# A change to a kernel

A Trainium2 kernel in Tile. Each change is traced through the code before it is run; then its result is given, and at the end why.

## The inputs

From the reference program:

~~~python
D_MODEL = 1024
BATCH = 1
SEQ = 2048
DEPTH = 1
DEC_BATCH = 8
DEC_SEQ = 8
PAST_LEN = 16384
PAGE_SIZE = 128
N_META = 16
D_CONV = D_MODEL
CONV_W = 31
D_POOL = D_MODEL
POOL_WINDOWS = (2, 4, 8, 16)
N_POOL_GROUPS = len(POOL_WINDOWS)
POOL_GC = D_POOL // N_POOL_GROUPS
POOL_MAX = max(POOL_WINDOWS)
D_FF = ((8 * D_MODEL // 3 + 127) // 128) * 128
FFN_CONV_W = 3
D_IN = 2 * D_CONV + D_POOL + 2 * D_MODEL
EPS = 1e-6
kernel_name = "hybrid_conformer_pool_convffn_decoder_step"
_first_inputs = setup_inputs
_narrow_inputs = setup_inputs
~~~

The reference program's inputs, by name, type and shape:

~~~text
x_prompt: float32 [1, 2048, 1024]
x_sample: float32 [8, 8, 1024]
state_conv: float32 [1, 8, 30, 1024]
state_pool: float32 [1, 8, 15, 1024]
state_ffn: float32 [1, 8, 2, 5632]
meta_tokens: float32 [16, 1024]
norm1_g: float32 [1, 1024]
w_in: float32 [1, 1024, 5120]
conv_dw: float32 [1, 31, 1024]
conv_b: float32 [1, 1024]
ln_g: float32 [1, 1024]
ln_b: float32 [1, 1024]
w_conv_out: float32 [1, 1024, 1024]
w_pool: float32 [1, 4, 256, 256]
pool_scale: float32 [1, 1024]
w_out: float32 [1, 1024, 1024]
norm2_g: float32 [1, 1024]
w_up: float32 [1, 1024, 5632]
ffn_dw: float32 [1, 3, 5632]
w_down: float32 [1, 2816, 1024]
final_g: float32 [1024]
~~~

## The kernel

This version passes the check below. Parts that the changes do not touch are left out, as marked.

~~~python
import sys
from contextlib import ExitStack
import concourse.bass as bass
import concourse.tile as tile
from concourse import mybir
from concourse._compat import with_exitstack
F32 = mybir.dt.float32
F32R = mybir.dt.float32r
I32 = mybir.dt.int32
AF = mybir.ActivationFunctionType
ALU = mybir.AluOpType
P = 128
D = 1024
KC = D // P
F = 2816
FC = F // P
CW = 31
HC = CW - 1
WINS = (2, 4, 8, 16)
HP = 15
NS = 8
TS = 8
NSAMP = NS * TS
N_META = 16
SEQ = 2048
NP_ALL = N_META + SEQ
EPS = 1e-6
MAGIC = float(0x5F3759DF)
NBLK = 3
SBLK = 2
TOT = NP_ALL + NSAMP
_W = TOT // NBLK // 4 * 4
WIDTHS = [_W + 4 * (i >= NBLK - (TOT - NBLK * _W) // 4) for i in range(NBLK)]
assert sum(WIDTHS) == TOT and all(w % 4 == 0 for w in WIDTHS)
COL0 = [sum(WIDTHS[:i]) for i in range(NBLK)]
NPB = [w - (NSAMP if i == SBLK else 0) for i, w in enumerate(WIDTHS)]
WMAX = max(WIDTHS)
O_N1, O_N2, O_FG, O_CB, O_LG, O_LB, O_PS, O_DW = 0, 8, 16, 24, 32, 40, 48, 56
O_FD = O_DW + KC * CW
O_IC = O_FD + 2 * FC * 3
O_ID = O_IC + 4 * 16
NCST = O_ID + P
S_SLOTS = 52
S_COLS = max(HC + WMAX, WMAX + 2)
W_BUFS = 4
RAW_BUFS = 2
F_GROUPS = (6, 6, 5, 5)
LEAD = 4
SURE = 2
MARGIN = 1.0
LATE = 110.0
AHEAD = 4
RESERVE = 3
SLACK = 0.0
CRIT = -20000.0
Q0 = 4
Q1 = 2
QB = (0, 2)
MID = 1
PRE = True
OWN = 2
POOL_ORDER = (1, 0, 3, 2)
BOTH, FIRST, SECOND = (0, 1), (0,), (1,)
SPLIT = (FIRST, SECOND)
class Pace:
    def __init__(self):
        self.free = dict(pe=0.0, dve=0.0, act=0.0, pool=0.0, dma=0.0)
        self.log = {}
        self.ring = {}
    @staticmethod
    def span(ap):
        return ap.offset, ap.offset + 1 + sum((n - 1) * s for s, n in ap.ap[1:])
    def over(self, ap):
        lo, hi = self.span(ap)
        return [v for (a, b), v in self.log.get(ap.tensor.name, {}).items() if a < hi and lo < b]
    def ready(self, ap, eng=None):
        return max((v[0][0] + (LATE if v[0][1] != eng else 0.0) for v in self.over(ap)), default=0.0)
    def put(self, eng, cost, outs, ins, late=0.0):
        t = self.free[eng]
        for ap in ins:
            t = max(t, self.ready(ap, eng))
        for ap in outs:
            t = max([t] + [e + (LATE if who != eng else 0.0) for v in self.over(ap) for e, who in v])
        self.free[eng] = t + cost * (MARGIN if eng == "dve" else 1.0)
        for k, aps in enumerate((outs, ins)):
            for ap in aps:
                v = self.log.setdefault(ap.tensor.name, {}).setdefault(self.span(ap), [(0.0, ""), (0.0, "")])
                v[k] = max(v[k], (self.free[eng] + late, eng))
    def alloc(self, tag, bufs, ap):
        ring = self.ring.setdefault(tag, [])
        if len(ring) >= bufs:
            old = self.log.get(ring[-bufs], {})
            end = max((max(v) for v in old.values()), default=(0.0, ""))
            self.log.setdefault(ap.tensor.name, {})[self.span(ap)] = [end, (0.0, "")]
        ring.append(ap.tensor.name)
        return ap
class Unit:
    def __init__(self, w, mm, post, needs, wait):
        self.w, self.mm, self.post, self.needs, self.wait = w, mm, post, needs, wait
        self.joined = False
class Task:
    def __init__(self, name, gen):
        self.name, self.gen, self.done, self.cond, self.start, self.after = name, gen, False, None, 0, ()
@with_exitstack
def trunk(ctx: ExitStack, tc: tile.TileContext, A, O):
    nc = tc.nc
    cpool = ctx.enter_context(tc.tile_pool(name="cpool", bufs=1))
    spool = ctx.enter_context(tc.tile_pool(name="spool", bufs=S_SLOTS))
    wpool = ctx.enter_context(tc.tile_pool(name="wpool", bufs=W_BUFS))
    mpool = ctx.enter_context(tc.tile_pool(name="mpool", bufs=2))
    ppool = ctx.enter_context(tc.tile_pool(name="ppool", bufs=4, space=bass.MemoryType.PSUM))
    pace = Pace()
    uid = [0]
    def nm(s):
        uid[0] += 1
        return f"{s}_{uid[0]}"
    def S(cols, dt=F32, what="s"):
        assert cols <= S_COLS
        t = spool.tile([P, cols], dt, tag="s", name=nm(what))
        held.append(t)
        return t
    held = []
    def room(k):
        def ok():
            held[:] = [t for t in held if sys.getrefcount(t) > 3]
            return len(held) + k <= S_SLOTS - RESERVE
        if not ok():
            yield "room", ok
    def PSUM():
        return pace.alloc("ps", 4, ppool.tile([P, 2, 512], F32, tag="ps", name=nm("ps")))
    def size(ap):
        n = 1
        for d in ap.shape[1:]:
            n *= d
        return n
    def tt(out, a, b, op):
        nc.vector.tensor_tensor(out=out, in0=a, in1=b, op=op)
        pace.put("dve", size(out) / 0.96 + 68, [out], [a, b])
    def stt(out, a, s, b, op0, op1):
        nc.vector.scalar_tensor_tensor(out=out, in0=a, scalar=s, in1=b, op0=op0, op1=op1)
        pace.put("dve", size(out) / 0.96 + (68 if isinstance(s, float) else 129), [out], [a, b])
    def ts(out, a, s1, s2, op0, op1=None):
        if op1 is None:
            nc.vector.tensor_scalar(out=out, in0=a, scalar1=s1, scalar2=None, op0=op0)
        else:
            nc.vector.tensor_scalar(out=out, in0=a, scalar1=s1, scalar2=s2, op0=op0, op1=op1)
        pace.put("dve", size(out) / 1.92 + 130, [out], [a])
    def act(out, a, func, **kw):
        nc.scalar.activation(out, a, func, **kw)
        ptr = sum(not isinstance(v, float) for v in kw.values())
        pace.put("act", size(out) / 1.2 + 93 + 93 * ptr + 51 * (a.space == bass.MemoryType.PSUM), [out], [a])
    def pcopy(out, a):
        nc.gpsimd.tensor_copy(out, a)
        pace.put("pool", 220.0, [out], [a])
    def load(out, src):
        nc.sync.dma_start(out=out, in_=src)
        pace.put("dma", size(out) * P * 4 / 340.0, [out], [], late=2000.0)
    def store(dst, src):
        nc.sync.dma_start(out=dst, in_=src)
        pace.put("dma", size(src) * P * 4 / 340.0, [], [src], late=2000.0)
    def mm(out, lhsT, rhs, start, stop, rate=1.0):
        nc.tensor.matmul(out, lhsT=lhsT, rhs=rhs, start=start, stop=stop)
        pace.put("pe", size(out) * rate / 2.4 + 2.5, [out], [lhsT, rhs])
    def split(src, hi, lo):
        act(hi, src, AF.Copy)
        tt(lo, src, hi.bitcast(F32), ALU.subtract)
    cst = cpool.tile([P, NCST], F32, tag="cst", name="cst")
    half = cpool.tile([P, O_FD - O_LG], F32, tag="half", name="half")
    ones = cpool.tile([P, P], F32, tag="ones", name="ones")
    ahist = cpool.tile([P, KC, HC], F32, tag="ahist", name="ahist")
    phist = cpool.tile([P, KC, HP], F32, tag="phist", name="phist")
    hhist = [cpool.tile([P, KC, 2], F32R, tag=f"hhist{i}", name=f"hhist{i}") for i in range(2)]
    uhist = cpool.tile([P, 2 * FC, 2], F32, tag="uhist", name="uhist")
    def col(o):
        return cst[:, o : o + 1]
    def hcol(o):
        return half[:, o - O_LG : o - O_LG + 1]
    def hw(b):
        return WIDTHS[b] // 2
    def cols(b, ts_):
        return ts_[0] * hw(b), (ts_[-1] + 1) * hw(b)
    def sb(ap, b, ts_):
        c0, c1 = cols(b, ts_)
        return ap[:, c0:c1].rearrange("p (a c) -> p a c", a=len(ts_))
    def ps_of(ps, b, ts_, off=0):
        return ps[:, : len(ts_), off : off + hw(b)]
    R = {}
    wq = []
    wsplits = {}
    wstate = {"load": 0, "split": 0, "done": 0}
    def w_loads():
        while wstate["load"] < min(len(wq), wstate["done"] + RAW_BUFS):
            src, n = wq[wstate["load"]][:2]
            raw = pace.alloc("raw", RAW_BUFS, wpool.tile([P, n], F32, tag="raw", name=nm("raw"), bufs=RAW_BUFS))
            load(raw, src)
            wq[wstate["load"]].append(raw)
            wstate["load"] += 1
    def w_split(i):
        while len(wq[i]) < 3:
            yield "cond", lambda: len(wq[i]) > 2
        n, raw = wq[i][1], wq[i][2]
        wh = pace.alloc("wh", W_BUFS, wpool.tile([P, n], F32R, tag="wh", name=nm("wh")))
        wl = pace.alloc("wl", W_BUFS, wpool.tile([P, n], F32R, tag="wl", name=nm("wl")))
        wq[i].append((wh, wl))
        yield "at", max(pace.ready(wh), pace.ready(raw))
        act(wh, raw, AF.Copy)
        yield at(wh)
        tt(wl, raw, wh.bitcast(F32), ALU.subtract)
        wstate["done"] += 1
        w_loads()
    def w_start(first):
        w_loads()
        while wstate["split"] < min(len(wq), first + LEAD):
            j = wstate["split"]
            wsplits[j] = Task(("w", j), w_split(j))
            wstate["split"] += 1
    def w_ahead(i, first):
        w_start(first)
        for j in sorted(wsplits):
            if j > min(i + SURE, first + LEAD - 1):
                break
            t = wsplits.pop(j)
            while not t.done:
                step(t, True)
    def gemm(ps, w, pairs, rng, woff=0):
        wh, wl = w
        last = len(pairs) - 1
        for k, (xh, xl) in enumerate(pairs):
            w0 = woff + k * P
            for i, (c0, c1) in enumerate(rng):
                o = ps[:, i, : c1 - c0]
                mm(o, wl[:, w0 : w0 + P], xh[:, c0:c1], k == 0, False)
                mm(o, wh[:, w0 : w0 + P], xl[:, c0:c1], False, False)
                mm(o, wh[:, w0 : w0 + P], xh[:, c0:c1], False, k == last)
            yield
    def rng(b, ts_, halo=0):
        h = hw(b)
        return [(t * h, (t + 1) * h + halo) for t in ts_]
    def at(ap):
        return "at", pace.ready(ap)
    def rsums(acc, n):
        ps = PSUM()
        k = 1 if n <= 512 else 2
        for t in range(k):
            mm(ps[:, t, : n // k], ones, acc[:, t * (n // k) : (t + 1) * (n // k)], True, True, 4.0)
        return ps[:, :k, : n // k]
    def rstd_of(src, n):
        acc = yield from sumsq(src, n)
        yield at(acc)
        halves = 1 if n <= 512 else 2
        h = n // halves
        at_ = [(t, c) for t in range(halves) for c in [*range(0, h - P + 1, P)] + [h - P] * (h % P > 0)]
        k = len(at_)
        ps = PSUM()
        for j, (t, c) in enumerate(at_):
            mm(ps[:, 0, j : j + 1], acc[:, t * h + c : t * h + c + P], ones[:, :1], True, True, 64.0)
        del acc
        yield at(ps)
        w = mpool.tile([P, 4, 6], F32, tag="rs", name=nm("rs"), bufs=3)
        v, r, m, q = (w[:, i, :k] for i in range(4))
        ts(v, ps[:, 0, :k], EPS, None, ALU.add)
        ts(r.bitcast(I32), v.bitcast(I32), -0.5, MAGIC, ALU.mult, ALU.add)
        tt(m, r, r, ALU.mult)
        stt(m, m, -1.0, v, ALU.mult, ALU.mult)
        ts(q, m, 0.375, 1.25, ALU.mult, ALU.add)
        tt(q, q, m, ALU.mult)
        stt(r, q, 1.875, r, ALU.add, ALU.mult)
        tt(m, r, r, ALU.mult)
        stt(m, m, -0.5, v, ALU.mult, ALU.mult)
        stt(r, m, 1.5, r, ALU.add, ALU.mult)
        for j, (t, c) in enumerate(at_):
            mm(ps[:, t, c : c + P], w[:, 1, j : j + 1].to_broadcast([P, P]), cst[:, O_ID : O_ID + P], True, True, 4.0)
        yield at(ps)
        yield from room(1)
        out = S(n)
        act(out.rearrange("p (a c) -> p a c", a=halves), ps[:, :halves, :h], AF.Copy)
        yield at(out)
        return out
    def sumsq(src, n):
        acc, prev = None, None
        for c in range(KC + 1):
            q = None
            if c < KC:
                s = yield from src(c)
                yield from room(1)
                q = S(n)
                act(q, s, AF.Square)
                del s
            if prev is not None:
                yield at(prev)
                if acc is None:
                    acc = prev
                else:
                    tt(acc, acc, prev, ALU.add)
            prev = q
        return acc
    def x_load(b, c, c0=0, c1=None):
        c1 = WIDTHS[b] if c1 is None else c1
        x = S(c1 - c0)
        load(x, A["x"][c, :, COL0[b] + c0 : COL0[b] + c1])
        return x
    def staggered(first):
        prev = None
        for c in range(KC + 1):
            cur = None
            if c < KC:
                cur = first(c)
                if not isinstance(cur, tuple):
                    cur = yield from cur
            if prev:
# ... lines 311 to 316 left out
    def norm1_first(ts_):
        c0, c1 = cols(0, ts_)
        xs = [x_load(0, c, c0, c1) for c in range(KC)]
        yield at(xs[0])
        def src(c):
            yield
            return xs[c]
        r = yield from rstd_of(src, c1 - c0)
        if ts_[0] == 0:
            R["h", 0] = [(S(WIDTHS[0], F32R), S(WIDTHS[0], F32R)) for _ in range(KC)]
        def first(c):
            stt(xs[c], xs[c], col(O_N1 + c), r, ALU.mult, ALU.mult)
            act(R["h", 0][c][0][:, c0:c1], xs[c], AF.Copy)
            return xs[c], *(x[:, c0:c1] for x in R["h", 0][c])
        yield from staggered(first)
    def norm1_rstd(b):
        W = WIDTHS[b]
        yield from room(3)
        xs = [x_load(b, c) for c in range(2)]
        def src(c):
            x = xs.pop(0)
            if c + 2 < KC:
                xs.append(x_load(b, c + 2))
            yield at(x)
            return x
        R["rstd1", b] = yield from rstd_of(src, W)
    def h_make(b, last):
        while ("rstd1", b) not in R:
            yield "cond", lambda: ("rstd1", b) in R
        W, r = WIDTHS[b], R["rstd1", b]
        xs = []
        h = []
        R["h", b] = h
        def first(c):
            while len(xs) + c < min(c + AHEAD, KC):
                yield from room(1)
                xs.append(x_load(b, len(xs) + c))
            x = xs.pop(0)
            yield at(x)
            stt(x, x, col(O_N1 + c), r, ALU.mult, ALU.mult)
            yield from room(2)
            hi, lo = S(W, F32R), S(W, F32R)
            act(hi, x, AF.Copy)
            h.append((hi, lo))
            return x, hi, lo
        yield from staggered(first)
        if last:
            del R["rstd1", b]
    def past(b, key, c, rows, src, bufs):
        if NPB[b] == WIDTHS[b]:
            return None
        def pre():
            t = mpool.tile([P, NS, rows + TS], F32, tag=key, name=nm(key), bufs=bufs)
            load(t, A[src][c])
            R[key, c] = t
        return pre
    def gate_post(b, c, ts_, ps):
        if ts_[0] == 0:
            R["t", b, c] = S(WIDTHS[b])
        act(sb(R["t", b, c], b, ts_), ps_of(ps, b, ts_), AF.Tanh, scale=0.5)
        yield
# ... lines 378 to 400 left out
    def sample_conv(c):
        ok = lambda: R.get(("a", SBLK, c), (0, 0, 0))[1]
        while not ok():
            yield "cond", ok
        s = R.pop(("sa", c))
        o = mpool.tile([P, NS, TS], F32, tag="sc", name=nm("sc"), bufs=KC)
        k = CW - 1
        act(o, s[:, :, k : k + TS], AF.Identity, scale=col(O_DW + c * CW + k), bias=col(O_CB + c))
        odd = mpool.tile([P, NS, TS], F32, tag="sc2", name=nm("sc2"), bufs=1)
        ts(odd, s[:, :, 1 : 1 + TS], col(O_DW + c * CW + 1), None, ALU.mult)
        yield at(o)
        for k in [0, *range(2, CW - 1)]:
            acc = odd if k % 2 else o
            stt(acc, s[:, :, k : k + TS], col(O_DW + c * CW + k), acc, ALU.mult, ALU.add)
            if k % 2:
                yield
        tt(o, o, odd, ALU.add)
        R["sc", c] = o
# ... lines 419 to 440 left out
    def conv_norm(b):
        W = WIDTHS[b]
        def sums(c):
            if c % 2 == 0:
                yield from conv_pair(b, c)
            yield
            return R["cv", b, c]
        acc = None
        for c in range(KC):
            cv = yield from sums(c)
            if c == 1:
                yield from room(1)
                acc = S(W)
                tt(acc, R["cv", b, 0], cv, ALU.add)
            elif c:
                tt(acc, acc, cv, ALU.add)
        yield at(acc)
        ps = rsums(acc, W)
        del acc
        yield at(ps)
        yield from room(1)
        mu = S(W)
        act(mu.rearrange("p (a c) -> p a c", a=2), ps, AF.Copy)
        def src(c):
            if c == 0:
                yield at(mu)
            cv = R["cv", b, c]
            tt(cv, cv, mu, ALU.subtract)
            yield
            return cv
        R["rstd", b] = yield from rstd_of(src, W)
    def silu(b):
        while ("rstd", b) not in R:
            yield "cond", lambda: ("rstd", b) in R
        W, r = WIDTHS[b], R.pop(("rstd", b))
        R["s", b] = []
        stage = {}
        for c in range(KC + 2):
            if c < KC:
                yield from room(3)
                cv = R.pop(("cv", b, c))
                tt(cv, cv, r, ALU.mult)
                t = S(W)
                act(t, cv, AF.Tanh, scale=hcol(O_LG + c), bias=hcol(O_LB + c))
                act(cv, cv, AF.Identity, scale=hcol(O_LG + c), bias=hcol(O_LB + c))
                stage[c] = (cv, t)
                del cv, t
            if 0 < c <= KC:
                cv, t = stage.pop(c - 1)
                yield at(cv)
                stt(t, t, 1.0, cv, ALU.add, ALU.mult)
                hi, lo = S(W, F32R), S(W, F32R)
                act(hi, t, AF.Copy)
                stage[c - 1] = (t, hi, lo)
                del cv, t, hi, lo
            if c > 1:
                t, hi, lo = stage.pop(c - 2)
                yield at(hi)
                tt(lo, t, hi.bitcast(F32), ALU.subtract)
                R["s", b].append((hi, lo))
                del t, hi, lo
            yield
    def pool_post(b, c, ps):
        W, h, n = WIDTHS[b], hw(b), NPB[b]
        samp = n != W
        g = c // 2
        u = S(HP + n)
        pcopy(u[:, :HP], phist[:, c, :])
        if samp:
            us = R.pop(("su", c))
            act(u[:, HP : HP + h], ps[:, 0, :h], AF.Copy)
            act(u[:, HP + h : HP + n], ps[:, 1, : n - h], AF.Copy)
            act(us[:, :, HP:], ps[:, 1, n - h : h].rearrange("p (a c) -> p a c", a=NS), AF.Copy)
# ... lines 514 to 518 left out
        def window(u):
            cur, step, L = u, 1, u.shape[-1]
            while step < WINS[g]:
                if len(u.shape) == 2:
                    nxt = S(L)
                else:
                    nxt = mpool.tile(list(u.shape), F32, tag="pu2", name=nm("uw"), bufs=2)
                lo = 2 * step - 1
                tt(nxt[..., lo:L], cur[..., lo:L], cur[..., lo - step : L - step], ALU.add)
                cur, step = nxt, 2 * step
            return cur
# ... lines 530 to 537 left out
        if b == 0:
            e = mpool.tile([P, 16], F32, tag="e", name=nm("e"), bufs=2)
            tt(e, cur[:, HP : HP + 16], cst[:, O_IC + 16 * g : O_IC + 16 * g + 16], ALU.mult)
            tt(pf[:, :16], e, u[:, HP : HP + 16], ALU.subtract)
        hi, lo = S(W, F32R), S(W, F32R)
# ... lines 543 to 546 left out
    def wp_post(b, c, ps):
        q = S(WIDTHS[b])
        act(sb(q, b, BOTH), ps_of(ps, b, BOTH), AF.Copy, scale=hcol(O_PS + c))
        R["pb", b, c] = q
        yield
    def gb_post(b, c, ps):
        t = S(WIDTHS[b])
        act(sb(t, b, BOTH), ps_of(ps, b, BOTH), AF.Tanh, scale=0.5)
        yield at(t)
        q = R["pb", b, c]
        stt(q, t, 1.0, q, ALU.add, ALU.mult)
    def ga_post(b, c, ps):
        t = S(WIDTHS[b])
        act(sb(t, b, BOTH), ps_of(ps, b, BOTH), AF.Tanh, scale=0.5)
        R["ta", b, c] = t
        yield
    def co_post(b, c, ps):
        W = WIDTHS[b]
        t, q = R.pop(("ta", b, c)), R.pop(("pb", b, c))
        stt(sb(t, b, BOTH), sb(t, b, BOTH), 1.0, ps_of(ps, b, BOTH), ALU.add, ALU.mult)
        stt(q, t, 0.5, q, ALU.mult, ALU.add)
        hi, lo = S(W, F32R), S(W, F32R)
        act(hi, q, AF.Copy)
        yield at(hi)
        tt(lo, q, hi.bitcast(F32), ALU.subtract)
        R.setdefault(("m", b), []).append((hi, lo))
    def x_again(b):
        for c in range(KC):
            R["x1", b, c] = x_load(b, c)
        yield
    def add_post(b, c, ts_, ps, key):
        x = R["x1", b, c]
        tt(sb(x, b, ts_), sb(x, b, ts_), ps_of(ps, b, ts_), ALU.add)
        if key:
            for t in ts_:
                R[key, b, t] = c + 1
        yield
    def x_part(b, ts_, key):
        c0, c1 = cols(b, ts_)
        def src(c):
            ok = lambda: all(R.get((key, b, t), 0) > c for t in ts_)
            while not ok():
                yield "cond", ok
            x = R["x1", b, c][:, c0:c1]
            yield at(x)
            return x
        return src
    def norm2(b, ts_):
        W, n = WIDTHS[b], NPB[b]
        c0, c1 = cols(b, ts_)
        r = yield from rstd_of(x_part(b, ts_, "x1n"), c1 - c0)
        if ts_[0] == 0:
            R["h2", b] = []
        def first(c):
            yield from room(3)
            t = S(c1 - c0)
            stt(t, R["x1", b, c][:, c0:c1], col(O_N2 + c), r, ALU.mult, ALU.mult)
            if ts_[0] == 0:
                pair = S(W + 2, F32R), S(W + 2, F32R)
                for i in range(2):
                    pcopy(pair[i][:, :2], hhist[i][:, c, :])
                R["h2", b].append(pair)
            hi, lo = (x[:, 2 + c0 : 2 + c1] for x in R["h2", b][c])
            act(hi, t, AF.Copy)
            return t, hi, lo
        yield from staggered(first)
        if ts_[-1] == 1 and b + 1 < NBLK:
            for c in range(KC):
                for i in range(2):
                    pcopy(hhist[i][:, c, :], R["h2", b][c][i][:, n : n + 2])
    def up_conv(b, m, ts_, ps, t):
        W, h, n = WIDTHS[b], hw(b), NPB[b]
        w = [col(O_FD + 3 * m + k) for k in range(3)]
        o = sb(t, b, ts_)
        act(o, ps_of(ps, b, ts_, 2), AF.Copy, scale=w[2])
        samp = n != W and ts_[-1] == 1
        if samp:
            us = R.pop(("sf", m))
            new = ps[:, len(ts_) - 1, 2 + n - h : 2 + h].rearrange("p (a c) -> p a c", a=NS)
            act(us[:, :, 2:], new, AF.Copy)
        yield at(t)
        stt(o, ps_of(ps, b, ts_, 1), w[1], o, ALU.mult, ALU.add)
        stt(o, ps_of(ps, b, ts_, 0), w[0], o, ALU.mult, ALU.add)
        if samp:
            o = t[:, n:].rearrange("p (a c) -> p a c", a=NS)
            ts(o, us[:, :, 2:], w[2], None, ALU.mult)
            stt(o, us[:, :, 1 : 1 + TS], w[1], o, ALU.mult, ALU.add)
            stt(o, us[:, :, 0:TS], w[0], o, ALU.mult, ALU.add)
            store(O["ffn_s"][m], us)
        if b == NBLK - 1 and ts_[-1] == 1:
            act(uhist[:, m, :], ps[:, len(ts_) - 1, n - h : 2 + n - h], AF.Copy)
    def v_post(b, f, ts_, ps):
        if ts_[0] == 0:
            R["v", b, f] = S(WIDTHS[b])
        yield from up_conv(b, f, ts_, ps, R["v", b, f])
    def g_post(b, f, ts_, ps):
        if ts_[0] == 0:
            R["g", b, f] = S(WIDTHS[b])
            R["f", b, f] = S(WIDTHS[b], F32R), S(WIDTHS[b], F32R)
        t, v = R["g", b, f], R["v", b, f]
        yield from up_conv(b, FC + f, ts_, ps, t)
        c0, c1 = cols(b, ts_)
        t, v = t[:, c0:c1], v[:, c0:c1]
        act(t, t, AF.Gelu_apprx_tanh)
        yield at(t)
        tt(v, v, t, ALU.mult)
        hi, lo = (x[:, c0:c1] for x in R["f", b, f])
        act(hi, v, AF.Copy)
        yield at(hi)
        tt(lo, v, hi.bitcast(F32), ALU.subtract)
        if ts_[-1] == 1:
            del R["v", b, f], R["g", b, f]
    def final(b, ts_):
        c0, c1 = cols(b, ts_)
        r = yield from rstd_of(x_part(b, ts_, "x2n"), c1 - c0)
        for c in range(KC):
            x = R["x1", b, c][:, c0:c1]
            stt(x, x, col(O_FG + c), r, ALU.mult, ALU.mult)
            store(O["y"][c, :, COL0[b] + c0 : COL0[b] + c1], x)
            if ts_[-1] == 1:
                del R["x1", b, c]
            yield
    units = []
    tasks = {}
    order = []
    mark = {}
    def W(src):
        wq.append([src, src.shape[1]])
        return len(wq) - 1
    def join(first):
        for u in units[first + 1 :]:
            u.joined = True
    def add_task(name, gen, start=0, after=()):
        tasks[name] = t = Task(name, gen)
        t.start, t.after = start, after
        order.append(t)
    def std_unit(w, pairs, b, ts_, post, needs=(), wait=False, halo=0, pre=None, drop=None):
        box = []
        def mmf(w):
            if pre:
                pre()
            ps = PSUM()
            box.append(ps)
            yield from gemm(ps, w, pairs(), rng(b, ts_, halo))
            if drop:
                del R[drop]
        def after():
            ps = box.pop()
            yield at(ps)
            yield from post(ps)
        units.append(Unit(w, mmf, after, needs, wait))
    def gate(b, c, w, nd, ts_=BOTH):
        std_unit(w, lambda: R["h", b], b, ts_, lambda ps: gate_post(b, c, ts_, ps), nd)
    def value(b, c, w, nd, ts_=BOTH, drop=False):
        std_unit(
            w, lambda: R["h", b], b, ts_, lambda ps: value_post(b, c, ts_, ps), nd,
            pre=past(b, "sa", c, HC, "st_conv", 3), drop=("h", b) if drop else None,
        )
    def w_gate(c):
        return W(A["w_in"][KC + c])
    def w_value(c):
        return W(A["w_in"][c])
    def G_first(own):
        halves = [(("h1", 0, FIRST),), (("h1", 0, SECOND),)]
        ws = [w_gate(0), w_value(0), w_gate(1)]
        for ts_, nd in zip(SPLIT, halves):
            i = len(units)
            gate(0, 0, ws[0], nd, ts_)
            value(0, 0, ws[1], nd, ts_)
            gate(0, 1, ws[2], nd, ts_)
            join(i)
        n0, n1 = halves[1], (("h1", 1),)
        value(0, 1, w_value(1), n0)
        for c in range(2, KC):
            both = c >= own
            w = w_gate(c)
            gate(0, c, w, n0)
            if both:
                gate(1, c, w, n1)
            w = w_value(c)
# ... lines 727 to 732 left out
    def G(b, nd):
        i = len(units)
        gate(b, 0, w_gate(0), nd)
        value(b, 0, w_value(0), nd)
        gate(b, 1, w_gate(1), nd)
        join(i)
        value(b, 1, w_value(1), nd)
        for c in range(2, KC):
            gate(b, c, w_gate(c), nd)
            value(b, c, w_value(c), nd, drop=c == KC - 1)
    def in_unit(b, part, c, post, nd, pre=None, drop=None):
        std_unit(
            W(A["w_in"][part * KC + c]), lambda: R["h", b], b, BOTH, lambda ps: post(b, c, ps), nd, pre=pre, drop=drop
        )
    def PG(b, nd, ga):
        def zp(c):
            in_unit(b, 2, c, pool_post, nd, past(b, "su", c, HP, "st_pool", 3))
        def wp(g):
            box = []
            def mmf(w):
                for d in range(2):
                    ps = PSUM()
                    box.append(ps)
                    yield from gemm(ps, w, [R["p", b, 2 * g + k] for k in range(2)], rng(b, BOTH), d * 2 * P)
                for k in range(2):
                    del R["p", b, 2 * g + k]
            def post():
                for d in range(2):
                    yield from wp_post(b, 2 * g + d, box.pop(0))
# ... lines 762 to 785 left out
    def C(b, nd, ga):
        mark["C", b] = len(units)
        for c in range(KC):
            if ga:
                in_unit(b, 3, c, ga_post, nd, drop=("h", b) if c == KC - 1 else None)
            std_unit(
                W(A["w_co"][c]), lambda: R["s", b], b, BOTH, lambda ps, c=c: co_post(b, c, ps), (("s", b),),
                drop=("s", b) if c == KC - 1 else None,
            )
            if not ga and c == 2:
                join(mark["C", b])
    def WO(b, parts):
        mark["WO", b] = len(units)
        for ts_ in parts:
            for c in range(KC):
                std_unit(
                    W(A["w_out"][c]), lambda: R["m", b], b, ts_,
                    lambda ps, c=c, ts_=ts_: add_post(b, c, ts_, ps, "x1n"), (("x", b),), wait=c == 0,
                    drop=("m", b) if ts_ == parts[-1] and c == KC - 1 else None,
                )
    def up(b, m, w, nd, ts_=BOTH):
        f = m % FC
        std_unit(
            w, lambda: R["h2", b], b, ts_, lambda ps: (g_post if m >= FC else v_post)(b, f, ts_, ps), nd, halo=2,
            pre=past(b, "sf", m, 2, "st_ffn", 3) if ts_[-1] == 1 else None,
            drop=("h2", b) if m == 2 * FC - 1 and ts_[-1] == 1 else None,
        )
    def w_up(m):
        return W(A["w_up"][m])
    def DN(b, f0, f1, parts=(BOTH,)):
        for ts_ in parts:
            for c in range(KC):
                def after(ps, c=c, ts_=ts_):
                    yield from add_post(b, c, ts_, ps, "x2n" if f1 == FC else None)
                    if c == KC - 1 and ts_[-1] == 1:
                        for f in range(f0, f1):
                            del R["f", b, f]
                std_unit(
                    W(A["w_dn"][c][:, f0 * P : f1 * P]), lambda: [R["f", b, f] for f in range(f0, f1)],
                    b, ts_, after, (), c == 0,
                )
    def FF(b, parts, last_parts):
        mark["FF", b] = len(units)
        ws = [w_up(0), w_up(FC), w_up(1)]
        for ts_ in parts:
            i = len(units)
            for m, w in zip((0, FC, 1), ws):
                up(b, m, w, (("h2", b, ts_),), ts_)
            join(i)
        nd = (("h2", b, parts[-1]),)
        f0, pend = 0, None
        for gs in F_GROUPS:
            for f in range(f0, f0 + gs):
                if f > 1:
                    up(b, f, w_up(f), nd)
                if f:
                    up(b, FC + f, w_up(FC + f), nd)
                if f == f0 and pend:
                    DN(b, *pend)
                    pend = None
            pend = (f0, f0 + gs)
            f0 += gs
        mark["up_end", b] = len(units)
        DN(b, *pend, last_parts)
    G_first(OWN)
    PG(0, (("h1", 0, SECOND),), True)
    parts = {0: SPLIT, NBLK - 1: SPLIT}
    for b in range(NBLK):
        if b:
            PG(b, (("h1b", b),), False)
        C(b, (("h1b", b),), b > 0)
        WO(b, parts.get(b, (BOTH,)))
        if 0 < b < NBLK - 1:
            mark["G", b + 1] = len(units)
            G(b + 1, (("h1", b + 1),))
        FF(b, parts.get(b, (BOTH,)), SPLIT if b == NBLK - 1 else (BOTH,))
    add_task(("h1", 0, FIRST), norm1_first(FIRST))
    add_task(("h1", 0, SECOND), norm1_first(SECOND))
    for b in range(NBLK):
        if b + 1 < NBLK:
            add_task(("r1", b + 1), norm1_rstd(b + 1), mark["WO", b] if b else 0)
            add_task(("h1", b + 1), h_make(b + 1, False), mark["WO", b] if b else 0, [("r1", b + 1)])
        if b == 0:
            add_task(("cv", 0), conv_norm(0))
        add_task(("s", b), silu(b), mark["mid", b] if b else mark["C", 0] - 2, [("cv", b)])
        add_task(("x", b), x_again(b), mark["WO", b])
        for ts_ in parts.get(b, (BOTH,)):
            add_task(("h2", b, ts_), norm2(b, ts_))
        for ts_ in SPLIT if b == NBLK - 1 else (BOTH,):
            add_task(("y", b, ts_), final(b, ts_))
        if b + 1 < NBLK:
            add_task(("h1b", b + 1), h_make(b + 1, True), mark["up_end", b], [("r1", b + 1)])
            if b + 1 == SBLK:
                for c in range(KC):
                    add_task(("sc", c), sample_conv(c))
            add_task(("cv", b + 1), conv_norm(b + 1), after=[("sc", c) for c in range(KC)] if b + 1 == SBLK else ())
    now = {"i": 0}
    def step(t, force=False):
        if not force and t.cond is not None and t.cond[0] != "at" and not t.cond[1]():
            return False
        t.cond = None
        try:
            y = next(t.gen)
        except StopIteration:
            t.done = True
            return True
        t.cond = y
        if force and y is not None and y[0] == "cond" and not y[1]():
            raise RuntimeError(f"{t.name} can't be forced")
        return True
    posts = []
    def wait(t):
        return t.cond[1] if t.cond is not None and t.cond[0] == "at" else 0.0
    def under_way():
        posts[:] = [t for t in posts if not t.done]
        for j in [j for j in wsplits if wsplits[j].done]:
            del wsplits[j]
        quiet = any(mark["WO", b] + Q0 <= now["i"] < mark["FF", b] + Q1 for b in QB)
        return (
            posts + [wsplits[j] for j in sorted(wsplits)]
            + [t for t in order if not t.done and t.start <= now["i"] and not (quiet and t.name[0] in ("cv", "sc"))]
        )
    def force(name):
        t = tasks[name]
        for other in t.after:
            force(other)
        free = pace.free
        while not t.done:
            if wait(t) <= free["dve"]:
                step(t, True)
                continue
            live = [o for o in under_way() if o is not t]
            if free["dve"] > free["pe"] - CRIT:
                live = [o for o in live if o.name[0] == "w" or o.name == "post"]
            if any(wait(o) <= free["dve"] and step(o) for o in live):
                continue
            o = min([t] + [o for o in live if free["dve"] < wait(o)], key=wait)
            free["dve"] = wait(o)
            step(o, o is t)
    def flush(keep):
        while len(posts) > keep:
            t = posts.pop(0)
            while not t.done:
                step(t, True)
    def drip():
        free = pace.free
        while free["dve"] < free["pe"] - SLACK:
            live = under_way() if free["act"] < free["pe"] else posts + [wsplits[j] for j in sorted(wsplits)]
            live = [t for t in live if not t.done]
            if any(wait(t) <= free["dve"] and step(t) for t in live):
                continue
            soon = [t for t in live if free["dve"] < wait(t) < free["pe"] - SLACK]
            if not soon:
                break
            t = min(soon, key=wait)
            free["dve"] = wait(t)
            step(t)
    with tc.manual_schedule():
        nc.gpsimd.memset(ones, 1.0 / D)
        if PRE:
            act(ahist[:, 0, :1], ones[:, :1], AF.Gelu_apprx_tanh)
        step(tasks["h1", 0, FIRST], True)
        w_start(0)
        load(cst, A["cst"])
        step(tasks["h1", 0, SECOND], True)
        nc.gpsimd.memset(ahist, 0.0)
        nc.gpsimd.memset(phist, 0.0)
        for i in range(2):
            nc.gpsimd.memset(hhist[i].bitcast(F32), 0.0)
        oldest = [u.w for u in units]
        for i in reversed(range(len(units) - 1)):
            oldest[i] = min(oldest[i], oldest[i + 1])
        i = 0
        while i < len(units):
            now["i"] = i
            e = i + 1
            while e < len(units) and units[e].joined:
                e += 1
            group = units[i:e]
            needs = [name for u in group for name in u.needs]
            flush(0 if group[0].wait or any(not tasks[name].done for name in needs) else 1)
            if i == 0:
                force(needs[0])
                act(half, cst[:, O_LG:O_FD], AF.Copy, scale=0.5)
            w_ahead(max(u.w for u in group), oldest[i])
            for name in needs:
                force(name)
            turns = [u.mm(wq[u.w][3]) for u in group]
            while turns:
                turns = [t for t in turns if next(t, turns) is not turns]
                if len(group) > MID:
                    drip()
            for u in group:
                posts.append(Task("post", u.post()))
            drip()
            i = e
        flush(0)
        for t in order:
            force(t.name)
        o = S(KC * HC).rearrange("p (a c) -> p a c", a=KC)
        act(o, ahist, AF.Copy, scale=0.5)
        store(O["conv_p"], o)
        store(O["pool_p"], phist)
        store(O["ffn_p"], uhist)
_OUTS = {
    "y": (KC, P, TOT),
    "conv_p": (P, KC, HC),
    "pool_p": (P, KC, HP),
    "ffn_p": (P, 2 * FC, 2),
    "conv_s": (KC, P, NS, HC + TS),
    "pool_s": (KC, P, NS, HP + TS),
    "ffn_s": (2 * FC, P, NS, 2 + TS),
}
def kernel(**inputs):
# ... lines 1000 to 1002 left out
    I = {k: np.asarray(v) for k, v in inputs.items()}
    def cols(v):
        return v.reshape(-1, P).T
    def wtiles(w):
        k, n = w.shape
        return np.ascontiguousarray(w.reshape(k // P, P, n // P, P).transpose(2, 1, 0, 3)).reshape(n // P, P, k)
    def state(s, new):
        b, r, c = s.shape
        out = np.zeros((c // P, P, b, r + new), s.dtype)
        out[:, :, :, :r] = s.transpose(2, 0, 1).reshape(c // P, P, b, r)
        return out
# ... lines 1014 to 1020 left out
    cst = np.concatenate(
        [
            cols(I["norm1_g"][0]), cols(I["norm2_g"][0]), cols(I["final_g"]), cols(I["conv_b"][0]),
            cols(I["ln_g"][0]), cols(I["ln_b"][0]), cols(I["pool_scale"][0]),
            I["conv_dw"][0].reshape(CW, KC, P).transpose(2, 1, 0).reshape(P, KC * CW),
            I["ffn_dw"][0].reshape(3, 2 * FC, P).transpose(2, 1, 0).reshape(P, 2 * FC * 3),
# ... lines 1027 to 1046 left out
    A = {k: nc.dram_tensor(f"in_{k}", v.shape, mybir.dt.from_np(v.dtype), kind="ExternalInput").ap() for k, v in arrays.items()}
    O = {k: nc.dram_tensor(f"out_{k}", s, F32, kind="ExternalOutput").ap() for k, s in _OUTS.items()}
# ... lines 1049 to 1055 left out
    def tail_p(t):
        p, c, r_ = t.shape
        return np.ascontiguousarray(t.transpose(2, 1, 0)).reshape(1, 1, r_, c * p)
    def tail_s(t, rows):
        c, p, b, r_ = t.shape
        return np.ascontiguousarray(t[:, :, :, r_ - rows :].transpose(2, 3, 0, 1)).reshape(1, b, rows, c * p)
# ... lines 1062 to 1067 left out
~~~

## The check

Each version is built for the chip and then run in the instruction-level simulator with its race detector on. The run must end, and the outputs must be finite and agree with the reference within bounds. A version can fail by a data race, a semaphore race, a deadlock, NaN or inf, wrong values, a read of memory that it has not written, or a refusal by the build. The simulator fills memory that was never written with NaN and refuses most reads of bytes that still belong to an earlier tile. Tile gives a tile its slot at its first write; tiles of one tag take their slots in the order in which the code first writes them, while other ready work may be reordered; a deadlock over slots is found when the kernel is built.

## Change 1, to the kernel above

~~~diff
--- before.py
+++ after.py
@@ -48,17 +48,27 @@
 LEAD = 4
 SURE = 2
 MARGIN = 1.0
-LATE = 110.0
+LATE = 130.0
 AHEAD = 4
 RESERVE = 3
-SLACK = 0.0
+SLACK = 200.0
 CRIT = -20000.0
 Q0 = 4
 Q1 = 2
 QB = (0, 2)
 MID = 1
 PRE = True
-OWN = 2
+SR = 3
+SB = 2
+LV = 0
+GJ = 2
+R1 = 0
+SMALL = 16
+WFIRST = False
+JOIN = 3
+DEFER = 0
+LAST_GROUPS = (8, 7, 7)
+OWN = 4
 POOL_ORDER = (1, 0, 3, 2)
 BOTH, FIRST, SECOND = (0, 1), (0,), (1,)
 SPLIT = (FIRST, SECOND)
@@ -120,10 +130,10 @@
         held.append(t)
         return t
     held = []
-    def room(k):
+    def room(k, spare=RESERVE):
         def ok():
             held[:] = [t for t in held if sys.getrefcount(t) > 3]
-            return len(held) + k <= S_SLOTS - RESERVE
+            return len(held) + k <= S_SLOTS - spare
         if not ok():
             yield "room", ok
     def PSUM():
@@ -135,10 +145,10 @@
         return n
     def tt(out, a, b, op):
         nc.vector.tensor_tensor(out=out, in0=a, in1=b, op=op)
-        pace.put("dve", size(out) / 0.96 + 68, [out], [a, b])
+        pace.put("dve", size(out) / 0.96 + 68 + 60 * (b.space == bass.MemoryType.PSUM), [out], [a, b])
     def stt(out, a, s, b, op0, op1):
         nc.vector.scalar_tensor_tensor(out=out, in0=a, scalar=s, in1=b, op0=op0, op1=op1)
-        pace.put("dve", size(out) / 0.96 + (68 if isinstance(s, float) else 129), [out], [a, b])
+        pace.put("dve", size(out) / 0.96 + (68 if isinstance(s, float) else 129) + SMALL * (size(out) < 128), [out], [a, b])
     def ts(out, a, s1, s2, op0, op1=None):
         if op1 is None:
             nc.vector.tensor_scalar(out=out, in0=a, scalar1=s1, scalar2=None, op0=op0)
@@ -161,9 +171,6 @@
     def mm(out, lhsT, rhs, start, stop, rate=1.0):
         nc.tensor.matmul(out, lhsT=lhsT, rhs=rhs, start=start, stop=stop)
         pace.put("pe", size(out) * rate / 2.4 + 2.5, [out], [lhsT, rhs])
-    def split(src, hi, lo):
-        act(hi, src, AF.Copy)
-        tt(lo, src, hi.bitcast(F32), ALU.subtract)
     cst = cpool.tile([P, NCST], F32, tag="cst", name="cst")
     half = cpool.tile([P, O_FD - O_LG], F32, tag="half", name="half")
     ones = cpool.tile([P, P], F32, tag="ones", name="ones")
@@ -188,8 +195,8 @@
     wq = []
     wsplits = {}
     wstate = {"load": 0, "split": 0, "done": 0}
-    def w_loads():
-        while wstate["load"] < min(len(wq), wstate["done"] + RAW_BUFS):
+    def w_loads(most=RAW_BUFS):
+        while wstate["load"] < min(len(wq), wstate["done"] + most):
             src, n = wq[wstate["load"]][:2]
             raw = pace.alloc("raw", RAW_BUFS, wpool.tile([P, n], F32, tag="raw", name=nm("raw"), bufs=RAW_BUFS))
             load(raw, src)
@@ -244,7 +251,7 @@
         for t in range(k):
             mm(ps[:, t, : n // k], ones, acc[:, t * (n // k) : (t + 1) * (n // k)], True, True, 4.0)
         return ps[:, :k, : n // k]
-    def rstd_of(src, n):
+    def rstd_ps(src, n):
         acc = yield from sumsq(src, n)
         yield at(acc)
         halves = 1 if n <= 512 else 2
@@ -271,11 +278,16 @@
         for j, (t, c) in enumerate(at_):
             mm(ps[:, t, c : c + P], w[:, 1, j : j + 1].to_broadcast([P, P]), cst[:, O_ID : O_ID + P], True, True, 4.0)
         yield at(ps)
+        return ps[:, :halves, :h]
+    def rstd_of(src, n):
+        ps = yield from rstd_ps(src, n)
         yield from room(1)
         out = S(n)
-        act(out.rearrange("p (a c) -> p a c", a=halves), ps[:, :halves, :h], AF.Copy)
+        act(wide(out, ps), ps, AF.Copy)
         yield at(out)
         return out
+    def wide(x, ps):
+        return x.rearrange("p (a c) -> p a c", a=ps.shape[1])
     def sumsq(src, n):
         acc, prev = None, None
         for c in range(KC + 1):
@@ -468,18 +480,23 @@
             tt(cv, cv, mu, ALU.subtract)
             yield
             return cv
-        R["rstd", b] = yield from rstd_of(src, W)
+        ps = yield from rstd_ps(src, W)
+        for c in range(KC):
+            cv = wide(R["cv", b, c], ps)
+            tt(cv, cv, ps, ALU.mult)
+            R["cvn", b] = c + 1
+            yield
     def silu(b):
-        while ("rstd", b) not in R:
-            yield "cond", lambda: ("rstd", b) in R
-        W, r = WIDTHS[b], R.pop(("rstd", b))
+        W = WIDTHS[b]
         R["s", b] = []
         stage = {}
         for c in range(KC + 2):
             if c < KC:
-                yield from room(3)
+                ok = lambda: R.get(("cvn", b), 0) > c
+                while not ok():
+                    yield "cond", ok
+                yield from room(3, SR)
                 cv = R.pop(("cv", b, c))
-                tt(cv, cv, r, ALU.mult)
                 t = S(W)
                 act(t, cv, AF.Tanh, scale=hcol(O_LG + c), bias=hcol(O_LB + c))
                 act(cv, cv, AF.Identity, scale=hcol(O_LG + c), bias=hcol(O_LB + c))
@@ -635,6 +652,7 @@
             store(O["ffn_s"][m], us)
         if b == NBLK - 1 and ts_[-1] == 1:
             act(uhist[:, m, :], ps[:, len(ts_) - 1, n - h : 2 + n - h], AF.Copy)
+            R["uhist"] = R.get("uhist", 0) + 1
     def v_post(b, f, ts_, ps):
         if ts_[0] == 0:
             R["v", b, f] = S(WIDTHS[b])
@@ -658,14 +676,26 @@
             del R["v", b, f], R["g", b, f]
     def final(b, ts_):
         c0, c1 = cols(b, ts_)
-        r = yield from rstd_of(x_part(b, ts_, "x2n"), c1 - c0)
+        r = yield from (rstd_ps if b == NBLK - 1 and ts_[-1] == 1 else rstd_of)(x_part(b, ts_, "x2n"), c1 - c0)
         for c in range(KC):
             x = R["x1", b, c][:, c0:c1]
-            stt(x, x, col(O_FG + c), r, ALU.mult, ALU.mult)
+            o = wide(x, r) if len(r.shape) == 3 else x
+            stt(o, o, col(O_FG + c), r, ALU.mult, ALU.mult)
             store(O["y"][c, :, COL0[b] + c0 : COL0[b] + c1], x)
             if ts_[-1] == 1:
                 del R["x1", b, c]
             yield
+    def histories():
+        yield from room(1)
+        o = S(KC * HC).rearrange("p (a c) -> p a c", a=KC)
+        act(o, ahist, AF.Copy, scale=0.5)
+        store(O["conv_p"], o)
+        store(O["pool_p"], phist)
+        del o
+        ok = lambda: R.get("uhist") == 2 * FC
+        while not ok():
+            yield "cond", ok
+        store(O["ffn_p"], uhist)
     units = []
     tasks = {}
     order = []
@@ -713,8 +743,11 @@
             i = len(units)
             gate(0, 0, ws[0], nd, ts_)
             value(0, 0, ws[1], nd, ts_)
+            if GJ == 2:
+                join(i)
             gate(0, 1, ws[2], nd, ts_)
-            join(i)
+            if GJ == 3:
+                join(i)
         n0, n1 = halves[1], (("h1", 1),)
         value(0, 1, w_value(1), n0)
         for c in range(2, KC):
@@ -813,6 +846,7 @@
     def w_up(m):
         return W(A["w_up"][m])
     def DN(b, f0, f1, parts=(BOTH,)):
+        first = len(units)
         for ts_ in parts:
             for c in range(KC):
                 def after(ps, c=c, ts_=ts_):
@@ -824,6 +858,8 @@
                     W(A["w_dn"][c][:, f0 * P : f1 * P]), lambda: [R["f", b, f] for f in range(f0, f1)],
                     b, ts_, after, (), c == 0,
                 )
+                if f1 == FC and c + 1 == JOIN and ts_ == parts[0]:
+                    join(first)
     def FF(b, parts, last_parts):
         mark["FF", b] = len(units)
         ws = [w_up(0), w_up(FC), w_up(1)]
@@ -834,13 +870,14 @@
             join(i)
         nd = (("h2", b, parts[-1]),)
         f0, pend = 0, None
-        for gs in F_GROUPS:
+        groups = LAST_GROUPS if b == NBLK - 1 else F_GROUPS
+        for gs in groups:
             for f in range(f0, f0 + gs):
                 if f > 1:
                     up(b, f, w_up(f), nd)
                 if f:
                     up(b, FC + f, w_up(FC + f), nd)
-                if f == f0 and pend:
+                if f == min(f0 + DEFER, FC - 1) and pend:
                     DN(b, *pend)
                     pend = None
             pend = (f0, f0 + gs)
@@ -863,11 +900,11 @@
     add_task(("h1", 0, SECOND), norm1_first(SECOND))
     for b in range(NBLK):
         if b + 1 < NBLK:
-            add_task(("r1", b + 1), norm1_rstd(b + 1), mark["WO", b] if b else 0)
+            add_task(("r1", b + 1), norm1_rstd(b + 1), mark["WO", b] if b else R1)
             add_task(("h1", b + 1), h_make(b + 1, False), mark["WO", b] if b else 0, [("r1", b + 1)])
         if b == 0:
             add_task(("cv", 0), conv_norm(0))
-        add_task(("s", b), silu(b), mark["mid", b] if b else mark["C", 0] - 2, [("cv", b)])
+        add_task(("s", b), silu(b), mark["mid", b] if b else mark["C", 0] - SB, [("cv", b)])
         add_task(("x", b), x_again(b), mark["WO", b])
         for ts_ in parts.get(b, (BOTH,)):
             add_task(("h2", b, ts_), norm2(b, ts_))
@@ -879,6 +916,7 @@
                 for c in range(KC):
                     add_task(("sc", c), sample_conv(c))
             add_task(("cv", b + 1), conv_norm(b + 1), after=[("sc", c) for c in range(KC)] if b + 1 == SBLK else ())
+    add_task(("hist",), histories(), mark["WO", NBLK - 1])
     now = {"i": 0}
     def step(t, force=False):
         if not force and t.cond is not None and t.cond[0] != "at" and not t.cond[1]():
@@ -901,8 +939,9 @@
         for j in [j for j in wsplits if wsplits[j].done]:
             del wsplits[j]
         quiet = any(mark["WO", b] + Q0 <= now["i"] < mark["FF", b] + Q1 for b in QB)
+        ws = [wsplits[j] for j in sorted(wsplits)]
         return (
-            posts + [wsplits[j] for j in sorted(wsplits)]
+            (ws + posts if WFIRST else posts + ws)
             + [t for t in order if not t.done and t.start <= now["i"] and not (quiet and t.name[0] in ("cv", "sc"))]
         )
     def force(name):
@@ -945,9 +984,23 @@
         if PRE:
             act(ahist[:, 0, :1], ones[:, :1], AF.Gelu_apprx_tanh)
         step(tasks["h1", 0, FIRST], True)
-        w_start(0)
-        load(cst, A["cst"])
-        step(tasks["h1", 0, SECOND], True)
+        if LV == 0:
+            w_start(0)
+            load(cst, A["cst"])
+            step(tasks["h1", 0, SECOND], True)
+        if LV == 1:
+            load(cst, A["cst"])
+            step(tasks["h1", 0, SECOND], True)
+            w_start(0)
+        if LV == 2:
+            w_loads(1)
+            load(cst, A["cst"])
+            step(tasks["h1", 0, SECOND], True)
+            w_start(0)
+        if LV == 3:
+            load(cst, A["cst"])
+            w_start(0)
+            step(tasks["h1", 0, SECOND], True)
         nc.gpsimd.memset(ahist, 0.0)
         nc.gpsimd.memset(phist, 0.0)
         for i in range(2):
@@ -982,11 +1035,6 @@
         flush(0)
         for t in order:
             force(t.name)
-        o = S(KC * HC).rearrange("p (a c) -> p a c", a=KC)
-        act(o, ahist, AF.Copy, scale=0.5)
-        store(O["conv_p"], o)
-        store(O["pool_p"], phist)
-        store(O["ffn_p"], uhist)
 _OUTS = {
     "y": (KC, P, TOT),
     "conv_p": (P, KC, HC),
~~~

### Trace

1. The hunks, in order.
 - Constants: `LATE`, `SLACK`, `OWN` 2 to 4, and new knobs.
 - `room` takes `spare`.
 - `tt`/`stt` change pace costs and read `b.space`.
 - `split` is removed.
 - `w_loads(most)` is added.
 - `rstd_of` is divided into `rstd_ps` (returns a PSUM view, tag "ps") and a copy; `wide` is added.
 - `conv_norm` multiplies `cv` by PSUM and sets `R["cvn", b]`; `silu` waits on that.
 - `up_conv` counts `uhist` writes; `final` may use PSUM; `histories` replaces the tail stores.
 - `G_first` joins two units; `DN` joins three; `FF` uses `LAST_GROUPS` and `DEFER`.
 - Task starts use `R1` and `SB`; `WFIRST` and `LV` select branches.

2. Widths. TOT = 2064 + 64 = 2128, and 2128 // 3 = 709, so `_W` = 708. The remainder is 4, so WIDTHS = 708, 708, 712 and halves are 354, 354, 356. `b.space` is asked of tiles such as `prev`. `act` already asks `a.space` of the raw tile in `act(wh, raw, AF.Copy)`, so the attribute exists on tiles.

3. Does `split` have a caller? The printed pairs all use `act(hi, ...)` followed by `tt(lo, ...)`, and none calls it. Lines inside `pool_post` are left out, so nothing is claimed for them.

4. Shapes of `rstd_ps`. For W = 708, `halves` = 2 and h = 354. It returns `ps[:, :2, :354]`. Starts are 0, 128 and 354 − 128 = 226 in each half, so the transposing matmuls cover columns 0..353 of both banks. No column is unwritten. `wide(R["cv", b, c], ps)` is [P, 2, 354], equal to the operand. The last block gives 356, with starts 0, 128, 228, also covered.

5. Legality of `tt(cv, cv, ps, ALU.mult)`. Input 0 is SBUF, input 1 is PSUM, output is SBUF. The Trainium skill's PSUM page allows a VectorE instruction at most one PSUM tensor input, and there is one. In `final`, `stt(o, o, col(O_FG + c), r, ...)` likewise has one, and the `col` pointer scalar is SBUF and does not count.

6. `final` with PSUM. For b = 2 and SECOND, n = 356, `halves` = 1, and the shape is three-dimensional, so `wide` gives [P, 1, 356]. `store` still takes `x`, which names the same bytes. The other cases get a two-dimensional `r` and take the old path.

7. Does `silu` take an unnormalised `cv`? `conv_norm` issues the multiply for c and then sets `cvn` to c + 1. `silu` at c waits for `cvn` > c before `R.pop(("cv", b, c))`. At c = 0 it needs 1; at c = 7 it needs 8. `conv_norm` never reads the key for c after that. When `silu` is forced, `after` names `("cv", b)`, so all eight are set first and the forced `cond` cannot raise. VectorE to ScalarE ordering on the tile is Tile's.

8. How long is the PSUM slot held? `ppool` has 4 slots of two banks, 8 banks in all. Before, the slot was freed after one copy; now it is held over eight multiplies with a yield after each. Suspicion: could a fifth PSUM tile's first matmul be placed ahead of the remaining multiplies, with a VectorE reader of that fifth tile also placed ahead of them? That would be a slot cycle. Being late by itself is not one: PE waits while VectorE proceeds to the multiplies.

9. Trips for step 8. One multiply costs 708 / 0.96 + 68 + 60 = 866 in `pace`, eight about 6.9 µs. One BOTH unit with eight pairs costs 8 · 2 · 3 · 354 / 2.4, about 7.1 µs of PE. `drip` runs while `dve` is more than 200 behind `pe`, with posts and weight splits ahead of the task. A weight split is about 1.1 µs of VectorE, and a post ranges from none (`gate_post`) to over 3 µs (`g_post`). The hold is therefore likely about one to three units, against three further slots. When `force(("cv", b))` runs, no unit allocates until it ends.

10. What lengthens the hold? Earlier entries of `order` have precedence, and `quiet` excludes "cv" tasks between `mark["WO", b] + 4` and `mark["FF", b] + 2` for b = 0 and 2. If `cv` for block 1 held its slot when that window opened, more than four units would pass, and their posts would be emitted ahead of the multiplies: a deadlock. `conv_pair` and part of `G_first`, which set when that task reaches its statistics, are left out. Stretching the hold widens an exposure already present at `yield at(ps)`. Not closed by a line; a possibility only. For b = 2 there is no `cv` left at `WO`, since `C` has forced `s`.

11. `histories`. It starts at `mark["WO", 2]`. The posts of `PG(2)` and `G(2)` lie before `C(2)`, and `flush` keeps at most one, so `phist` has its last writer already issued. `C(2)` needed `("s", 2)`, so the convolution is finished as well. The exact writers of `ahist` are left out in `value_post`. `uhist` is counted once per m in block 2 where `ts_[-1] == 1`: 44 values of m, with FIRST halves uncounted. 2 · FC = 44, so the equality is met exactly, and `flush(0)` precedes the final `force`. The store follows every write.

12. `G_first` with `GJ` = 2. Unit i + 1 is joined; `gate(0, 1, ws[2])` stands alone. `ws` are 0, 1, 2 and are used again for SECOND; `oldest` stays 0 until then, so at most splits 0..3 are made in four slots. `OWN` = 4 puts block 1's gates for c = 2, 3 elsewhere; the lines are left out.

13. `DN` with `JOIN` = 3. At c = 2 `join(first)` marks units first + 1 and first + 2. The group has three PSUM tiles, and its first unit has `wait`, so posts are flushed. Three weights fit four "wh" slots with `oldest` = first. Groups of three already occur in `FF`. `DEFER` = 0 gives `min(f0, 21)` = f0, the old test.

14. `LAST_GROUPS` = 8 + 7 + 7 = 22 = FC. The widest weight is 8 · 128 = 1024 columns, equal to `w_in`'s, so tags do not grow. S slots in block 2: `h2` 16, `x1` 8, nine `f` pairs 18, `v` and `g` 2, histories 1: 45 of 52. The remaining 7 serve the temporary squares, and before `h2` is dropped no `final` runs. After the last `up` it drops 16. It fits.

15. The remaining knobs: `LV` = 0 runs the former three lines; `WFIRST` False, `R1` = 0, `SB` = 2 and `SR` = 3 reproduce old values. `most` defaults to `RAW_BUFS`.

16. Weighing. Operand rules, coverage, counts and slot totals close. The riskiest new access is the multiply from a PSUM tile held over eight yields. Its value is safe by `R["cvn", b] = c + 1` and Tile's release after the last reader. Its one open fault is a slot cycle under an unlucky schedule, not shown by any printed line; steps 9 and 10 make it possible but not expected. The forecast is a pass, with deadlock as the runner-up.

Verdict before the run: it passes the check (chance of passing: 77 in 100).

### Result

The version passed the check.

## Why change 1 passed

A near version deadlocked:

~~~text
DeadlockException: Deadlock detected!
Tile raw_11_102 (needed by I-103, InstDMACopy from kernel.py::164) is waiting for a slot of tag 'raw' of pool 'wpool' (bufs=2); all of that tag's slots are held by raw_10_100, raw_9_98.
If the tiles on a line above must be live at the same time, raise bufs= for their tag or give some of them another tag.
  line 1079, in kernel: with tile.TileContext(nc) as tc:
~~~

From that version to this one (the hunks that bear on the fault; 13 others are left out):

~~~diff
--- before.py
+++ after.py
@@ -197,6 +196,6 @@
     wsplits = {}
     wstate = {"load": 0, "split": 0, "done": 0}
-    def w_loads(n=RAW_BUFS):
-        while wstate["load"] < min(len(wq), wstate["done"] + n):
+    def w_loads(most=RAW_BUFS):
+        while wstate["load"] < min(len(wq), wstate["done"] + most):
             src, n = wq[wstate["load"]][:2]
             raw = pace.alloc("raw", RAW_BUFS, wpool.tile([P, n], F32, tag="raw", name=nm("raw"), bufs=RAW_BUFS))
~~~

The easiest place to break was the new argument of `w_loads`. Its loop body runs `src, n = wq[wstate["load"]][:2]`, so any bound called `n` is overwritten by a weight's column count. This version names the bound `most`, and `wstate["load"] < min(len(wq), wstate["done"] + most)` stays at 0 + 2: two loads, then one more for each finished split. That matches tag "raw" with `RAW_BUFS = 2`.

The near version has `def w_loads(n=RAW_BUFS)` and tests `wstate["done"] + n`. After the first load `n` is 1024, the width of a `w_in` weight, so only `len(wq)` still limits the loop.

The names in the message fit. `norm1_first(FIRST)` makes eight x tiles, numbers 1 to 8; then come raw_9 and raw_10, and raw_11 is the third load. It is written inside the first `w_start(0)`, before any `w_split` has read raw_9. The rule comes from the message, the statement under The check that tiles of one tag are first written in code order, and the order that `tc.manual_schedule()` fixes on each engine. The kernel before the change took no argument and used `RAW_BUFS` directly.

On a chip. No chip run of this version is shown, and a pass in the simulator leaves that open.

The trace in hindsight. Step 1 is false in one detail: only `tt` reads `b.space`; `stt` gains only the `SMALL` term. Steps 8 and 10 claim too much when they call one long-held PSUM tile a slot cycle. The message reports a wait when all slots of the tag are held, and one tile held by `cv` leaves three of the four "ps" slots, which units can use again once their posts have read them.

Step 15 decided the risky place, but only with "`most` defaults to `RAW_BUFS`". It did not test whether the loop body rebinds the bound, which is the exact fault of the near version, so the real risk was closed by half. Step 16 instead ranked the PSUM tile held over eight multiplies as riskiest. The doubt left in step 10, a slot cycle if `cv` for block 1 holds its tile into the quiet window, is settled by the pass for this schedule only; other settings are not run. Steps 3, 10, 11 and 12 say that they touch left-out lines. Step 11 speaks of the `phist` writers, whose lines in `pool_post` are partly left out.

To carry over. When a constant in a loop bound becomes a function argument, check that the loop body does not assign the same name, and count the first trips against the tag's `bufs`.
